# A change to a kernel

A Trainium2 kernel in raw Bass. Each change is traced through the code before it is run; then its result is given, and at the end why.

## The inputs

From the reference program:

~~~python
D_MODEL = 2048
BATCH = 1
SEQ = 256
DEPTH = 1
N_MEM = 256
D_MIX = 2 * D_MODEL
D_SSD = D_MIX // 2
D_SC = D_MIX - D_SSD
SSD_HEADDIM = 64
SSD_HEADS = D_SSD // SSD_HEADDIM
SSD_GROUPS = 4
SSD_STATE = 128
SSD_CONV = 4
SSD_CHUNK = 256
D_XBC = D_SSD + 2 * SSD_GROUPS * SSD_STATE
DT_MIN = 1e-3
DT_MAX = 1e-1
SC_CONV = 3
SC_GROUPS = 16
XA_HEADS = 4
XA_HEADDIM = 128
D_XA = XA_HEADS * XA_HEADDIM
D_FF = ((8 * D_MODEL + 3 * 256 - 1) // (3 * 256)) * 256
NORM_EPS = 1e-5
D_IN_PROJ = D_SSD + D_XBC + SSD_HEADS + 3 * D_SC
IN_SPLITS = [D_SSD,
             D_SSD + D_XBC,
             D_SSD + D_XBC + SSD_HEADS,
             D_SSD + D_XBC + SSD_HEADS + D_SC,
             D_SSD + D_XBC + SSD_HEADS + 2 * D_SC]
CHUNK = 64
Q_BLOCK = 128
HEAD_DIM = 64
N_HEADS_DIFF = D_MODEL // (4 * HEAD_DIM)
N_HEADS_SB = D_MODEL // (4 * HEAD_DIM)
N_HEADS_CH = D_MODEL // (4 * HEAD_DIM)
DIFF_WIDTH = N_HEADS_DIFF * 2 * HEAD_DIM
SB_WIDTH = N_HEADS_SB * HEAD_DIM
def setup_inputs(seed=0):
    out = dict(first_inputs(seed))
    for name, value in second_inputs(seed + 1).items():
        if name != "x":
            out[name + "_2"] = value
    return out
def setup_inputs(seed=0):
    import zlib
    import numpy as np
    out = dict(_drawn_inputs(seed))
    spreads = {}
    factors = {'d_skip': 6.176,
     'ssd_norm': 3.839,
     'sc_norm': 4.28,
     'mem_norm': 8.0,
     'norm_xa': 8.0,
     'norm_ffn': 4.111,
     'lambda_q2_2': 8.0,
     'lambda_k2_2': 7.822,
     'diff_subln_2': 2.747,
     'sb_norm_2': 2.841,
     'ch_norm_2': 2.889,
     'conv_b_2': 7.018,
     'lambda_q1_2': 64.0,
     'lambda_k1_2': 8.0,
     'ffn_norm_2': 3.43}
    for name, (base, spread) in spreads.items():
        noise = np.random.default_rng([zlib.crc32(name.encode()), seed]).standard_normal(out[name].shape)
        drawn = base * np.exp(spread * noise) if base else spread * noise
        out[name] = jnp.asarray(drawn.astype(out[name].dtype))
    for name, factor in factors.items():
        out[name] = (out[name] * factor).astype(out[name].dtype)
    return out
~~~

## The kernel

This version passes the check below. Parts that the changes do not touch are left out, as marked.

~~~python
from contextlib import ExitStack
import numpy as np
import concourse.bass as bass
from concourse import mybir
F32 = mybir.dt.float32
F32R = mybir.dt.float32r
ALU = mybir.AluOpType
ACT = mybir.ActivationFunctionType
AX = mybir.AxisListType.X
P = 128
T = 256
BLK = 128
SUB = 8 * BLK
UNIT = 2 * SUB
NRAW = 3
# ... lines 16 to 29 left out
    _o += _w
# ... lines 31 to 36 stand in the diff
        out[name] = (at, w)
        at += w
    return out, at
C1OFF, NC1 = offsets(C1)
C2OFF, NC2 = offsets(C2)
UNITS = [("w_in", 89), ("w_out", 32), ("w_q", 4), ("w_k", 4), ("w_v", 4), ("w_o", 4), ("ffn", 132),
         ("w_qkv_2", 48), ("w_o_2", 16), ("ffn_2", 132)]
class Engine:
    def __init__(self, sem):
        self.sem, self.n, self.todo = sem, 0, []
    def __call__(self, fn, *waits, sig=True):
        if sig:
            self.n += 1
        self.todo.append((waits, fn, self.sem if sig else None))
        return (self.sem, self.n)
    def dma(self, out, in_, sem, *waits):
        self.todo.append((waits, lambda e: e.dma_start(out, in_).then_inc(sem, 16), None))
    def play(self, e):
        seen = {}
        for waits, fn, sem in self.todo:
            need = {}
            for s, v in waits:
# ... lines 59 to 66 left out
            if sem is not None:
                ins.then_inc(sem, 1)
class Pool:
    def __init__(self, bufs):
        self.free = [(b, ()) for b in bufs]
    def get(self):
        return self.free.pop(0)
    def put(self, buf, *toks):
        self.free.append((buf, toks))
# ... lines 76 to 79 left out
        self.free = ()
# ... lines 81 to 84 left out
def build(nc, d, out):
    ctx = ExitStack()
    with ctx:
        def sb(name, shape, dt=F32):
            return ctx.enter_context(nc.sbuf_tensor(name, shape, dt))
        def sem(name):
            return ctx.enter_context(nc.semaphore(name))
# ... lines 92 to 94 left out
        X = sb("X", [P, 16 * T])
        H = Operand(sb("H", [P, 2, 16 * T], F32R))
# ... lines 97 to 99 left out
        AR = sb("AR", [P, 17152])
        PS = ctx.enter_context(nc.psum_tensor("PS", [P, 8, 512], F32))
        pe, act, dve, pool, sp = (Engine(sem(n)) for n in ("s_pe", "s_act", "s_dve", "s_pool", "s_sp"))
        s_w = [sem(f"s_w{i}") for i in range(NRAW)]
        s_x = [sem(f"s_x{i}") for i in range(4)]
        s_c, s_v, s_m, s_c2, s_g, s_h, s_out = (sem(n) for n in ("s_c", "s_v", "s_m", "s_c2", "s_g", "s_h", "s_out"))
# ... lines 106 to 111 left out
        SM = AR[:, g1:g1 + 512]
# ... lines 113 to 120 left out
        ident, tri = cst("ident"), cst("tri")
# ... lines 122 to 129 stand in the diff
        hi_tok, lo_tok, done = {}, {}, {}
        state = {"load": 0, "split": 0, "blk": 0}
        def load():
# ... lines 133 to 137 left out
            waits = (lo_tok[2 * (u - NRAW) + 1],) if u >= NRAW else ()
            sp.dma(raw[:, u % NRAW, :], d[name][i], s_w[u % NRAW], *waits)
        def split():
# ... lines 141 to 151 left out
                            hi_tok[s], landed, *used)
# ... lines 153 to 166 stand in the diff
        def mm(out_, l, r, start, stop, *waits, sig=False):
            return pe(lambda e: e.matmul(out_, l, r, start=start, stop=stop), *waits, sig=sig)
        def block(width, outs, pairs, first, last, waits):
            b = state["blk"]
            s, o = b // 8, (b % 8) * BLK
            state["blk"] = b + width
            ws = (hi_tok[s], lo_tok[s]) + tuple(waits)
# ... lines 174 to 176 left out
            for n, (out_, (xh, xl)) in enumerate(zip(outs, pairs)):
                ops = [(wh, xh), (wh, xl), (wl, xh)] if width == 1 else [(xh, wh), (xl, wh), (xh, wl)]
                for i, (l, r) in enumerate(ops):
                    sig = i == 2 and n == len(outs) - 1 and (end or last)
                    tok = mm(out_, l, r, first and i == 0, last and i == 2, *(ws if n == i == 0 else ()), sig=sig)
# ... lines 182 to 187 stand in the diff
            bank, free = acc.get()
            for m in range(n):
                for k in range(K):
                    tok = block(1, [bank[:, m * T:(m + 1) * T]], [(op.hi(k0 + k), op.lo(k0 + k))], k == 0, k == K - 1,
                                op.tok[k0 + k] + (free if k == 0 else ()))
            return bank, tok
# ... lines 194 to 200 left out
        def halves(op, k, n, src, *waits):
            hi, lo = op.hi(k, n), op.lo(k, n)
            a = act(lambda e: e.activation(hi, src, ACT.Copy), *waits, *op.free)
            b = dve(lambda e: e.tensor_tensor(lo, src, hi.bitcast(F32), ALU.subtract), a, *waits, *op.free)
# ... lines 205 to 207 left out
        def root(dst, ms, scale, eps, *waits):
            a = act(lambda e: e.activation(dst, ms, ACT.Ln, bias=eps, scale=scale), *waits)
            return a, act(lambda e: e.activation(dst, dst, ACT.Exp, scale=-0.5), a)
        class Sum:
# ... lines 212 to 214 left out
            def add(self, src, *waits):
                if self.tok is None:
                    self.tok = act(lambda e: e.activation(self.buf, src, ACT.Square), *waits, *self.w)
                    return self.tok
                q, w = tmp.get()
                a = act(lambda e: e.activation(q, src, ACT.Square), *waits, *w)
                self.tok = pool(lambda e: e.tensor_tensor(self.buf, self.buf, q, ALU.add), a, self.tok)
                tmp.put(q, self.tok)
                return a
# ... lines 224 to 231 stand in the diff
                t = mm(bank[:, 0:T], ones, s.buf[:, T:2 * T], False, True, sig=True)
                if self.cols is not None:
                    for i in range(2):
                        mm(bank[:, T + i:T + i + 1], s.buf[:, i * P:(i + 1) * P], ones[:, 0:1], True, False)
                        t = mm(bank[:, T + i:T + i + 1], s.buf[:, T + i * P:T + (i + 1) * P], ones[:, 0:1], False, True,
                               sig=True)
                    root(self.cols, bank[:, T:T + 2], 1.0 / 2048, self.eps, t)
                a, self.ok = root(self.r, bank[:, 0:T], 1.0 / 2048, self.eps, t, *self.free)
                misc.put(bank, a)
                tmp.put(s.buf, t)
# ... lines 242 to 249 left out
        def times(dst, src, r, *waits):
            return dve(lambda e: e.tensor_tensor(two(dst), two(src), both(r), ALU.mult), *waits)
        def gained(op, k, src, gain, *waits):
            hi, lo, g = op.hi(k), op.lo(k), col(gain, k) if isinstance(gain, str) else gain[:, k:k + 1]
            a = act(lambda e: e.activation(hi, src, ACT.Copy, scale=g), *waits, *op.free)
            b = dve(lambda e: e.scalar_tensor_tensor(lo, src, g, hi.bitcast(F32), ALU.mult, ALU.subtract), a, *waits, *op.free)
# ... lines 256 to 260 left out
        for _ in range(NRAW):
            load()
        C_OK, V_OK = (s_c, 16), (s_v, 16)
        dve(None, V_OK, sig=False)
        act(None, V_OK, sig=False)
# ... lines 266 to 275 left out
        RN, RSQ, RN2 = AR[:, 16896:17152], SM[:, 224:480], SM[:, 224:480]
        sx = Sum()
        nx = Norm(sx, col("eps5"), RN)
        def first_squares():
            for k in range(0, 16, 2):
                sx.add(xt(k, 2), (s_x[k // 4], 16))
# ... lines 282 to 293 stand in the diff
            last = w[width - 1]()
            if bias is None:
                t = dve(lambda e: e.tensor_scalar(dst[:, 0:T], src[:, 0:T], last, None, ALU.mult), *waits)
            else:
                t = dve(lambda e: e.tensor_scalar(dst[:, 0:T], src[:, 0:T], last, bias, ALU.mult, ALU.add), *waits)
            for sh in range(1, width):
                wi = w[width - 1 - sh]()
                t = dve(lambda e, sh=sh, wi=wi: e.scalar_tensor_tensor(
                    dst[:, sh:T], src[:, 0:T - sh], wi, dst[:, sh:T], ALU.mult, ALU.add), t)
            return t
# ... lines 304 to 310 stand in the diff
            misc.put(bank, a1)
            for i in range(2):
                c = dve(lambda e, i=i: e.scalar_tensor_tensor(
                    v[:, i * T:(i + 1) * T], v[:, i * T:(i + 1) * T], col("sc_norm", 2 * j + i), q[:, i * T:(i + 1) * T],
                    ALU.mult, ALU.mult), rt, vt)
            tmp.put(q, c)
            tmp.put(v, halves(Y, 2 * j, 2, v, c))
# ... lines 318 to 328 stand in the diff
            for i in range(2):
                vt = conv(v[:, i * T:(i + 1) * T], u[:, i * T:(i + 1) * T],
                          lambda n, i=i, j=j: col("sc_conv_w", n * 16 + 2 * j + i), None, (c,) + w, 3)
            tmp.put(u, vt)
            vt = times(v, v, RN, vt)
# ... lines 334 to 340 stand in the diff
            t = times(u, bank, RN, t, *w)
            acc.put(bank, t)
# ... lines 343 to 347 left out
            a = act(lambda e: e.activation(dst if dst is not None else q, q, ACT.Silu), ct, *waits)
            if dst is not None:
                tmp.put(q, a)
            return q, a
        for i in range(4):
            _, bc_tok = xbc(16 + 2 * i, Z[:, i * 512:(i + 1) * 512], None)
# ... lines 354 to 359 stand in the diff
                t = mm(bank[:, 256:384], BM[:, g * T + 128:(g + 1) * T], CM_[:, g * T + 128:(g + 1) * T], True, True, sig=True)
# ... lines 361 to 367 stand in the diff
        arow = SM[:, 128:160]
        adt = SM[:, 160:224]
        ssd_ready = []
        def dt_task():
# ... lines 372 to 374 left out
            c = dve(lambda e: e.tensor_tensor(xv, bdt[0:32, 0:T], RN[0:32, :], ALU.mult), tdt, *w, *w2)
            acc.put(bdt, c)
            c = dve(lambda e: e.tensor_scalar(xv, xv, col("dt_bias")[0:32, :], None, ALU.add), c)
            a = act(lambda e: e.activation(ab, xv, ACT.Abs), c)
# ... lines 379 to 385 stand in the diff
            c = dve(lambda e: e.tensor_scalar(mk, u1, 0.0, None, ALU.is_equal), c, *wm)
            k1 = dve(lambda e: e.tensor_tensor(u1, u1, mk, ALU.add), c)
            k2 = dve(lambda e: e.tensor_tensor(ab, ab, mk, ALU.add), c)
            k3 = dve(lambda e: e.reciprocal(rc, u1), k1)
# ... lines 390 to 396 stand in the diff
                        k6, *f)
# ... lines 398 to 405 left out
                                                                 arow, ALU.mult, ALU.mult), c, ar)
# ... lines 407 to 413 stand in the diff
            t = mm(bank[:, 32:64], tri[:, 0:128], adt[:, 32:64], False, True, sig=True)
# ... lines 415 to 424 stand in the diff
                    tt = pe(lambda e, t=t, i=i: e.transpose(bank[:, t * T + i * P:t * T + (i + 1) * P],
                                                              q[:, i * T + t * P:i * T + (t + 1) * P], ident), a, *f)
            dst = XS.rearrange("p (t n) -> p t n", t=2)[:, :, j * T:(j + 1) * T]
            xs_tok[j] = act(lambda e: e.activation(dst, bank.rearrange("p (t n) -> p t n", t=2), ACT.Copy), tt)
            misc.put(bank, xs_tok[j])
# ... lines 430 to 447 stand in the diff
                bank, f = misc.get()
                w0 = [ADT[:, 2 * p, h:h + 1].to_broadcast([P, P]) for p in range(2)]
                w1 = [ADT[:, 2 * p + 1, h:h + 1].to_broadcast([P, P]) for p in range(2)]
                mm(bank[:, 0:384], w0[0], TRIr, True, False, *ssd_ready, *f)
# ... lines 452 to 464 left out
                c0 = dve(lambda e, h=h, E=E, cb=cb: e.scalar_tensor_tensor(
                    E[:, 0:256], cb[:, 0:256], dtT[:, h:h + 1], E[:, 0:256], ALU.mult, ALU.mult), a0, cb_tok[g])
                c1_ = dve(lambda e, h=h, E=E, cb=cb: e.scalar_tensor_tensor(
                    E[:, 256:384], cb[:, 256:384], dtT[:, 32 + h:33 + h], E[:, 256:384], ALU.mult, ALU.mult), a1)
                for o, cc in ((0, c0), (256, c1_)):
# ... lines 470 to 476 stand in the diff
                mm(o, XS[:, 64 * h:64 * h + 64], E[:, 0:256], True, False, c, xs_tok[h // 4], *f)
                t = mm(o[:, 128:256], XS[:, 2048 + 64 * h:2048 + 64 * h + 64], E[:, 256:384], False, True, sig=True)
                tmp.put(E, t)
# ... lines 480 to 487 stand in the diff
            for p in range(2):
# ... lines 489 to 495 stand in the diff
            r = qs[0][:, 0:T]
# ... lines 497 to 503 stand in the diff
                    c = dve(lambda e, k=k: e.scalar_tensor_tensor(
                        Z[:, k * T:(k + 1) * T], Z[:, k * T:(k + 1) * T], col("ssd_norm", k), r, ALU.mult, ALU.mult),
                        rt, z_tok[k])
# ... lines 507 to 517 stand in the diff
            if op is not None:
                for i in range(2):
                    gained(op, 2 * j + i, xt(2 * j + i), gain, c)
            if s is not None:
# ... lines 522 to 525 left out
        Y.free = (t,)
        drain()
# ... lines 528 to 532 left out
        def mem_squares():
            for k in range(0, 16, 2):
                sm.add(XS[:, k * T:(k + 2) * T], (s_m, 16))
                if k % 4:
                    yield
            yield from nm.task()
        def mem_operand():
            for k in range(16):
# ... lines 541 to 547 stand in the diff
            residual(bank, t, j, sx, Y, "norm_xa")
# ... lines 549 to 556 stand in the diff
            dst = QT[:, j * 512:(j + 1) * 512]
            q_tok = dve(lambda e, bank=bank, dst=dst: e.scalar_tensor_tensor(
                two(dst), two(bank), 128.0 ** -0.5, both(RN), ALU.mult, ALU.mult), t, need(nx), *z_end)
            acc.put(bank, q_tok)
        Y.free = (t,)
        drain()
# ... lines 563 to 569 left out
        def xa_head(h):
            st = stat[:, 8 * h:8 * h + 8]
            bank, f = misc.get()
            for t in range(2):
                tt = mm(bank[:, t * T:(t + 1) * T], QT[:, h * T + t * P:h * T + (t + 1) * P], KT[:, h * T:(h + 1) * T],
                        True, True, q_tok, k_tok, *f, sig=t == 1)
            c = dve(lambda e: e.tensor_reduce(st[:, 0:2], bank.rearrange("p (t n) -> p t n", t=2), AX, ALU.max, negate=True), tt)
            Pb, w = tmp.get()
            for t in range(2):
                a = act(lambda e, t=t: e.activation(Pb[:, t * T:(t + 1) * T], bank[:, t * T:(t + 1) * T], ACT.Exp,
                                                     bias=st[:, t:t + 1], accum_out=st[:, 2 + t:3 + t]), c, *w)
            misc.put(bank, a)
            c = dve(lambda e: e.reciprocal(st[:, 4:6], st[:, 2:4]), a)
# ... lines 583 to 589 stand in the diff
                    tt = pe(lambda e, m=m, t=t: e.transpose(bank[:, m * T + t * P:m * T + (t + 1) * P],
                                                              Pb[:, t * T + m * P:t * T + (m + 1) * P], ident), cn, *f)
            PT, w = tmp.get()
# ... lines 593 to 599 stand in the diff
            for m in range(2):
                tt = mm(bank[:, 0:T], VM[:, m * 512 + h * P:m * 512 + (h + 1) * P], PT[:, m * T:(m + 1) * T],
                        m == 0, m == 1, a, *v_tok, *f, sig=m == 1)
# ... lines 603 to 609 stand in the diff
                v_tok.append(act(lambda e, j=j, m=m, b=banks[m]: e.activation(
                    VM[:, m * 512 + j * T:m * 512 + (j + 1) * T], b[:, 0:T], ACT.Copy, scale=mcol[:, m:m + 1]), t, nm.ok))
                acc.put(banks[m], v_tok[-1])
        H.free = (t,)
# ... lines 614 to 619 stand in the diff
            residual(bank, t, j, sx, H, "norm_ffn")
        Y.free = (t,)
# ... lines 622 to 628 stand in the diff
                    q, w = tmp.get()
                    tg = times(q, bg, RN, tg, need(n), *w)
                    acc.put(bg, tg)
# ... lines 632 to 652 left out
        g12 = SM[:, 480:496]
        g12_tok = dve(lambda e: e.tensor_tensor(g12, vec[:, VOFF["norm_final"][0]:VOFF["norm_final"][0] + 16],
                                                vec[:, VOFF["attn_norm_2"][0]:VOFF["attn_norm_2"][0] + 16], ALU.mult))
        act(None, g12_tok, sig=False)
        dve(None, g12_tok, sig=False)
# ... lines 658 to 665 stand in the diff
        n1 = Norm(sx, col("eps5"), RN, SM[:, 496:498])
        s2 = Sum()
        n2 = Norm(s2, col("eps6"), RN2, SM[:, 498:500])
        rr = []
        def middle():
            yield from n1.task()
            for k in range(16):
                c = dve(lambda e, k=k: e.scalar_tensor_tensor(xt(k), xt(k), col("norm_final", k), RN, ALU.mult, ALU.mult),
                        n1.ok, *H.tok[k])
                if k % 2:
# ... lines 676 to 685 stand in the diff
        lam = SM[:, 0:16]
        lv = k2("lam")
        Dr, MCr = CR[:, 0:384], CR[:, 384:448]
        dr_tok = dve(lambda e: e.tensor_copy(Dr, k2("dist")))
        mc_tok = dve(lambda e: e.tensor_copy(MCr, k2("mc")))
# ... lines 691 to 702 left out
        c = dve(lambda e: e.reciprocal(lam[:, 7:8], lam[:, 6:7]), c)
        c0 = dve(lambda e: e.tensor_tensor(lam[:, 8:9], lam[:, 5:6], lam[:, 7:8], ALU.mult), c)
        c1_ = dve(lambda e: e.tensor_tensor(lam[:, 9:10], lam[:, 7:8], lam[:, 7:8], ALU.mult), c)
# ... lines 706 to 711 stand in the diff
        g8 = G_row[0:8, :]
        act.dma(g8[:, 127:319], d["rel"], s_g, *gw)
        c = dve(lambda e: e.tensor_copy(g8[:, 0:127], g8[:, 127:128].to_broadcast([8, 127])), (s_g, 16), *gw)
# ... lines 715 to 717 left out
        act.dma(scratch, g8, s_g, c)
        hank_src = bass.AP(tensor=scratch.tensor, offset=0, ap=[[1, P], [512, 8], [1, 256]])
        tmp.put(G_row, (s_g, 32))
        QA, KA, VA = AR[:, 0:2048], AR[:, 2048:4096], AR[:, 4096:6144]
# ... lines 722 to 737 stand in the diff
                    a = act(lambda e, j=j, m=m, b=banks[m]: e.activation(
# ... lines 739 to 750 stand in the diff
            misc.put(bank, a1)
            yield
# ... lines 753 to 755 left out
        def turn(Wb, wt):
# ... lines 757 to 759 left out
            WT, w = tmp.get()
            a = act(lambda e: e.activation(WT[:, 0:384], bank[:, 0:384], ACT.Copy), tt, *w)
            misc.put(bank, a)
# ... lines 763 to 776 stand in the diff
                    cm = dve(lambda e, o=o, n=n, i=i, bank=bank, c=c: e.tensor_reduce(
                        st[:, 2 * c + i:2 * c + i + 1], bank[:, o:o + n], AX, ALU.max, negate=True), tt)
                Pb, w = tmp.get()
                for o, n, i in ((0, 128, 0), (128, 256, 1)):
                    a = act(lambda e, o=o, n=n, i=i, bank=bank, c=c, Pb=Pb: e.activation(
                        Pb[:, o:o + n], bank[:, o:o + n], ACT.Exp, bias=st[:, 2 * c + i:2 * c + i + 1],
# ... lines 783 to 787 left out
            r0 = dve(lambda e: e.tensor_scalar(st[:, 8:10], st[:, 8:10], inv, None, ALU.mult), r, *lam_ok)
            r1 = dve(lambda e: e.tensor_scalar(st[:, 10:12], st[:, 10:12], nlam, None, ALU.mult), r)
            for o, n, i in ((0, 128, 0), (128, 256, 1)):
                m = dve(lambda e, o=o, n=n, i=i: e.tensor_scalar(Ps[1][:, o:o + n], Ps[1][:, o:o + n],
                                                                 st[:, 10 + i:11 + i], None, ALU.mult), r1)
# ... lines 793 to 803 stand in the diff
            yield from scaled(bank, tt, ones, 1.0 / 128, eps_a, gain_a, h, *lam_ok)
# ... lines 805 to 814 stand in the diff
            o_bank = None
# ... lines 816 to 822 stand in the diff
                q, w2 = tmp.get()
                z_, q_ = z[:, 0:384], q[:, 0:384]
                zc = dve(lambda e, bank=bank, z_=z_: e.tensor_tensor(z_, bank[:, 0:384], CMk, ALU.mult), tt, *w)
                misc.put(bank, zc)
                a = act(lambda e, z_=z_, q_=q_: e.activation(q_, z_, ACT.Abs), zc, *w2)
                a = act(lambda e, q_=q_: e.activation(q_, q_, ACT.Exp, scale=-1.0), a)
# ... lines 829 to 835 stand in the diff
                tt = mm(bank[:, 256:384], TRI2, q[:, 256:384], True, True, sig=True)
                tmp.put(q, tt)
                c = dve(lambda e, bank=bank, z_=z_: e.tensor_tensor(z_, bank[:, 0:384], z_, ALU.add), tt)
# ... lines 839 to 851 stand in the diff
        def band_pair(i):
# ... lines 853 to 863 stand in the diff
                tt = mm(bank[:, 320:384], Ir, MCr, False, True, sig=True)
                for o, n, k in ((0, 128, 0), (128, 256, 1)):
                    cm = dve(lambda e, o=o, n=n, k=k, bank=bank, st=st: e.tensor_reduce(
                        st[:, k:k + 1], bank[:, o:o + n], AX, ALU.max, negate=True), tt)
                Pb, w = tmp.get()
                for o, n, k in ((0, 128, 0), (128, 256, 1)):
                    a = act(lambda e, o=o, n=n, k=k, bank=bank, Pb=Pb, st=st: e.activation(
                        Pb[:, o:o + n], bank[:, o:o + n], ACT.Exp, bias=st[:, k:k + 1], accum_out=st[:, 2 + k:3 + k]), cm, *w)
                misc.put(bank, a)
                r = dve(lambda e, st=st: e.reciprocal(st[:, 4:6], st[:, 2:4]), a)
# ... lines 874 to 897 stand in the diff
        drain()
        sx = Sum()
        for j in range(8):
            bank, t = mtiles(Y, 8, 2, 8)
            residual(bank, t, j, sx, H, "ffn_norm_2")
        Y.free = (t,)
        sx = ffn(True, col("eps6"), None, None)
        outs = 0
        nx = Norm(sx, col("eps6"), RN)
        for _ in nx.task():
# ... lines 908 to 913 left out
        sp(None, (s_out, outs), (s_g, 32), (s_h, 16), sig=False)
        assert state["blk"] == 16 * len(order), (state, len(order))
        with nc.Block() as blk:
            @blk.sync
            def _(e):
                sp.play(e)
            @blk.scalar
            def _(e):
                act.play(e)
            @blk.vector
            def _(e):
                dve.play(e)
            @blk.gpsimd
            def _(e):
                pool.play(e)
            @blk.tensor
            def _(e):
# ... lines 931 to 951 left out
def layout(a):
    f = np.float32
    w = a["w_in"][0]
    z, xs, bc = w[:, 0:2048], w[:, 2048:4096], w[:, 4096:5120]
    dt = np.concatenate([w[:, 5120:5152], np.zeros((2048, 96), f)], axis=1)
    su, sb_, sc = w[:, 5152:7200], w[:, 7200:9248], w[:, 9248:11296]
# ... lines 958 to 1017 left out
~~~

## The check

Each version is built for the chip and then run in the instruction-level simulator with its race detector on. The run must end, and the outputs must be finite and agree with the reference within bounds. A version can fail by a data race, a semaphore race, a deadlock, NaN or inf, wrong values, a read of memory that it has not written, or a refusal by the build. The simulator fills memory that was never written with NaN and refuses most reads of bytes that still belong to an earlier tile.

## Change 1, to the kernel above

~~~diff
--- before.py
+++ after.py
@@ -31,6 +31,7 @@
 NVEC = _o
 C1 = [("ident", 128), ("tri", 384), ("mneg", 128)]
 C2 = [("bd", 128), ("tri2", 128), ("flip", 128), ("nm", 384), ("cm", 384), ("dist", 384), ("mc", 64), ("lam", 256)]
+C2_KEPT = 1152
 def offsets(table):
     out, at = {}, 0
     for name, w in table:
@@ -122,8 +123,8 @@
         ones = tri[:, 128:256]
         TRIr, MNr, Ir = CR[:, 0:384], CR[:, 384:512], CR[:, 512:640]
         sI = [CR[:, 640 + 128 * i:768 + 128 * i] for i in range(2)]
-        acc = Pool([PS[:, i, :] for i in range(4)])
-        misc = Pool([PS[:, i, :] for i in range(4, 8)])
+        acc = Pool([PS[:, i, :] for i in range(3)])
+        misc = Pool([PS[:, i, :] for i in range(3, 8)])
         tmp = Pool(list(g_bufs))
         order = [(name, i) for name, n in UNITS for i in range(n)]
         n_sub = 2 * len(order)
@@ -153,14 +154,23 @@
             if s % 2:
                 load()
         active, queue = [], []
-        def step(width=2):
-            while queue and len(active) < width:
-                active.append(queue.pop(0))
-            for g in list(active):
+        room = [2]
+        def holding(n, task):
+            return n, task
+        def step(width=4):
+            while queue and len(active) < width and queue[0][0] <= room[0]:
+                n, g = queue.pop(0)
+                room[0] -= n
+                active.append((n, g))
+            for n, g in list(active):
                 try:
                     next(g)
                 except StopIteration:
-                    active.remove(g)
+                    active.remove((n, g))
+                    room[0] += n
+        def pause(n):
+            for _ in range(n):
+                yield
         def drain():
             while queue or active:
                 step()
@@ -182,6 +192,7 @@
             if end:
                 done[s] = tok
                 split()
+            if (b + width) % 4 == 0:
                 step()
             return tok
         def mtiles(op, K, n=2, k0=0):
@@ -224,8 +235,8 @@
         class Norm:
             def __init__(self, s, eps, r, cols=None, free=()):
                 self.s, self.eps, self.r, self.cols, self.free, self.ok = s, eps, r, cols, free, None
-            def task(self):
-                yield
+            def task(self, lag=4):
+                yield from pause(lag)
                 s = self.s
                 bank, f = misc.get()
                 mm(bank[:, 0:T], ones, s.buf[:, 0:T], True, False, s.tok, *f)
@@ -282,12 +293,13 @@
                 if k % 4:
                     yield
             pe(None, cr2, C_OK, sig=False)
-            yield from nx.task()
-        queue.append(first_squares())
+            yield from nx.task(6)
+        queue.append(holding(1, first_squares()))
         rsq = []
         mix = [AR[:, o:o + 512] for o in range(9728, G0, 512)]
         for b in mix:
             tmp.put(b)
+        room[0] += 4
         Z, XS, CB = AR[:, 0:4096], AR[:, 4096:8192], AR[:, 8192:9728]
         def conv(dst, src, taps, bias, waits, width):
             w = [lambda i=i: taps(i) for i in range(width)]
@@ -304,7 +316,7 @@
         def sc_norm(j, v, vt):
             q, w = tmp.get()
             a = act(lambda e: e.activation(q, v, ACT.Square), vt, *w)
-            yield
+            yield from pause(4)
             bank, f = misc.get()
             t = mm(bank, ones, q, True, True, a, *f, sig=True)
             a1, rt = root(q, bank, 1.0 / 128, col("eps5"), t)
@@ -318,11 +330,11 @@
         for j in range(8):
             bu, tu = mtiles(H, 16)
             u, w = tmp.get()
+            bc, tc = mtiles(H, 16)
             if j == 0:
                 rsq.append(dve(lambda e: e.tensor_tensor(RSQ, RN, RN, ALU.mult), need(nx)))
             a = times(u, bu, RSQ, tu, rsq[0], *w)
             acc.put(bu, a)
-            bc, tc = mtiles(H, 16)
             c = dve(lambda e, u=u, bc=bc: e.tensor_tensor(u, bc, u, ALU.mult), tc, a)
             acc.put(bc, c)
             v, w = tmp.get()
@@ -334,7 +346,7 @@
             bb, tb = mtiles(H, 16)
             vt = dve(lambda e, v=v, bb=bb: e.tensor_tensor(v, bb, v, ALU.mult), tb, vt)
             acc.put(bb, vt)
-            queue.append(sc_norm(j, v, vt))
+            queue.append(holding(1, sc_norm(j, v, vt)))
         def xbc(i0, dst, ready, *waits):
             bank, t = mtiles(H, 16)
             u, w = tmp.get()
@@ -354,6 +366,7 @@
         BM, CM_ = Z[:, 0:1024], Z[:, 1024:2048]
         cb_tok = [None] * 4
         def cb_task():
+            yield from pause(4)
             for g in range(4):
                 bank, f = misc.get()
                 mm(bank[:, 0:256], BM[:, g * T:g * T + 128], CM_[:, g * T:(g + 1) * T], True, True, bc_tok, *f)
@@ -361,7 +374,7 @@
                 cb_tok[g] = act(lambda e, g=g, bank=bank: e.activation(CB[:, g * 384:(g + 1) * 384], bank[:, 0:384], ACT.Copy), t)
                 misc.put(bank, cb_tok[g])
                 yield
-        queue.append(cb_task())
+        queue.append(holding(0, cb_task()))
         bdt, tdt = mtiles(H, 16, 1)
         dtT = SM[:, 0:64]
         nacs = SM[:, 64:128]
@@ -379,7 +392,7 @@
             a = act(lambda e: e.activation(e1, ab, ACT.Exp, scale=-1.0), a)
             c1_ = dve(lambda e: e.tensor_scalar(u1, e1, 1.0, None, ALU.add), a)
             a = act(lambda e: e.activation(ab, u1, ACT.Ln), c1_)
-            yield
+            yield from pause(2)
             c = dve(lambda e: e.tensor_scalar(u1, u1, -1.0, None, ALU.add), a)
             m, wm = tmp.get()
             mk, rc = m[0:32, 0:T], m[0:32, T:2 * T]
@@ -390,7 +403,7 @@
             k4 = dve(lambda e: e.tensor_tensor(ab, ab, e1, ALU.mult), k2)
             k5 = dve(lambda e: e.tensor_tensor(ab, ab, rc, ALU.mult), k3, k4)
             k6 = dve(lambda e: e.scalar_tensor_tensor(xv, xv, 0.0, ab, ALU.max, ALU.add), k5)
-            yield
+            yield from pause(4)
             bank, f = misc.get()
             for t in range(2):
                 tt = pe(lambda e, t=t: e.transpose(bank[:, t * 32:(t + 1) * 32], xv[:, t * P:(t + 1) * P], ident[0:32, 0:32]),
@@ -407,7 +420,7 @@
             h = dve(lambda e: e.tensor_copy(ADT[:, 0:2, :], adt), c2)
             l = dve(lambda e: e.tensor_tensor(ADT[:, 2:4, :], adt, ADT[:, 0:2, :].bitcast(F32).rearrange("p a b -> p (a b)"),
                                               ALU.subtract), h)
-            yield
+            yield from pause(3)
             bank, f = misc.get()
             mm(bank[:, 0:32], tri[:, 0:128], adt[:, 0:32], True, True, c2, *f)
             mm(bank[:, 32:64], ones, adt[:, 0:32], True, False)
@@ -415,10 +428,10 @@
             c = dve(lambda e: e.tensor_scalar(nacs, bank[:, 0:64], -1.0, None, ALU.mult), t)
             misc.put(bank, c)
             ssd_ready.extend([c, l])
-        queue.append(dt_task())
+        queue.append(holding(3, dt_task()))
         xs_tok = [None] * 8
         def xs_task(j, q, a):
-            yield
+            yield from pause(5)
             bank, f = misc.get()
             for t in range(2):
                 for i in range(2):
@@ -430,18 +443,13 @@
             tmp.put(q, tt)
         for j in range(8):
             q, a = xbc(2 * j, None, None)
-            queue.append(xs_task(j, q, a))
-        drain()
+            queue.append(holding(0, xs_task(j, q, a)))
+        while None in cb_tok:
+            step()
         z_tok = [None] * 16
-        for j in range(8):
-            bank, t = mtiles(H, 16)
-            zj = Z[:, j * 512:(j + 1) * 512]
-            c = times(zj, bank, RN, t, *cb_tok)
-            acc.put(bank, c)
-            a = act(lambda e, zj=zj: e.activation(zj, zj, ACT.Silu), c)
-            z_tok[2 * j] = z_tok[2 * j + 1] = a
-        H.free = (t,)
         def ssd_pair(i):
+            while len(ssd_ready) < 2 or xs_tok[i // 2] is None:
+                yield
             es = []
             for h in (2 * i, 2 * i + 1):
                 g = h // 8
@@ -470,7 +478,9 @@
                     c = dve(lambda e, h=h, E=E, o=o: e.scalar_tensor_tensor(
                         E[:, o:o + 128], ident, col("d_skip", h), E[:, o:o + 128], ALU.mult, ALU.add), cc)
                 es.append((h, E, c))
-            yield
+            yield from pause(6)
+            while z_tok[i] is None:
+                yield
             bank, f = misc.get()
             for h, E, c in es:
                 o = bank[64 * (h % 2):64 * (h % 2) + 64, 0:T]
@@ -480,8 +490,9 @@
             zt = Z[:, i * T:(i + 1) * T]
             z_tok[i] = dve(lambda e: e.tensor_tensor(zt, bank[:, 0:T], zt, ALU.mult), t, z_tok[i])
             misc.put(bank, z_tok[i])
+            pair_done[i] = True
         def ssd_group(g):
-            while any(z_tok[i] in z_silu for i in range(4 * g, 4 * g + 4)):
+            while not all(pair_done[4 * g:4 * g + 4]) or not z_all:
                 yield
             zs = [Z[:, (4 * g + 2 * p) * T:(4 * g + 2 * p + 2) * T] for p in range(2)]
             qs = []
@@ -489,7 +500,7 @@
                 q, w = tmp.get()
                 a = act(lambda e, p=p, q=q: e.activation(q, zs[p], ACT.Square), z_tok[4 * g + 2 * p], z_tok[4 * g + 2 * p + 1], *w)
                 qs.append(q)
-            yield
+            yield from pause(4)
             bank, f = misc.get()
             for n in range(4):
                 t = mm(bank[:, 0:T], ones, qs[n // 2][:, (n % 2) * T:(n % 2 + 1) * T], n == 0, n == 3, a, *f, sig=n == 3)
@@ -497,7 +508,7 @@
             a1, rt = root(r, bank[:, 0:T], 1.0 / 512, col("eps5"), t)
             misc.put(bank, a1)
             tmp.put(qs[1], t)
-            yield
+            yield from pause(2)
             for p in range(2):
                 for i in range(2):
                     k = 4 * g + 2 * p + i
@@ -507,11 +518,20 @@
                 last = halves(H, 4 * g + 2 * p, 2, zs[p], c)
             tmp.put(qs[0], c)
             z_end.append(last)
-        z_silu, z_end = set(z_tok), []
+        pair_done, z_all, z_end = [False] * 16, [], []
         for g in range(4):
             for i in range(4):
-                queue.append(ssd_pair(4 * g + i))
-            queue.append(ssd_group(g))
+                queue.append(holding(2, ssd_pair(4 * g + i)))
+            queue.append(holding(2, ssd_group(g)))
+        for j in range(8):
+            bank, t = mtiles(H, 16)
+            zj = Z[:, j * 512:(j + 1) * 512]
+            c = times(zj, bank, RN, t, *cb_tok)
+            acc.put(bank, c)
+            a = act(lambda e, zj=zj: e.activation(zj, zj, ACT.Silu), c)
+            z_tok[2 * j] = z_tok[2 * j + 1] = a
+        H.free = (t,)
+        z_all.append(t)
         def residual(bank, t, j, s=None, op=None, gain=None):
             c = dve(lambda e: e.tensor_tensor(xt(2 * j, 2), xt(2 * j, 2), bank, ALU.add), t)
             acc.put(bank, c)
@@ -541,7 +561,7 @@
                 gained(H, k, XS[:, k * T:(k + 1) * T], "mem_norm", (s_m, 16))
                 if k % 2:
                     yield
-        queue.append(mem_squares())
+        queue.append(holding(1, mem_squares()))
         sx = Sum()
         for j in range(8):
             bank, t = mtiles(H, 16)
@@ -549,8 +569,8 @@
         H.free = (t,)
         drain()
         nx = Norm(sx, col("eps5"), RN)
-        queue.append(nx.task())
-        queue.append(mem_operand())
+        queue.append(holding(0, nx.task()))
+        queue.append(holding(0, mem_operand()))
         KT, VM, QT = Z[:, 0:1024], Z[:, 1024:2048], Z[:, 2048:3072]
         for j in range(2):
             bank, t = mtiles(Y, 16)
@@ -583,7 +603,7 @@
             for t in range(2):
                 cn = dve(lambda e, t=t: e.tensor_scalar(Pb[:, t * T:(t + 1) * T], Pb[:, t * T:(t + 1) * T],
                                                         st[:, 4 + t:5 + t], None, ALU.mult), c)
-            yield
+            yield from pause(5)
             bank, f = misc.get()
             for m in range(2):
                 for t in range(2):
@@ -593,7 +613,7 @@
             a = act(lambda e: e.activation(PT, bank, ACT.Copy), tt, *w)
             misc.put(bank, a)
             tmp.put(Pb, tt)
-            yield
+            yield from pause(2)
             while len(v_tok) < 4:
                 yield
             bank, f = misc.get()
@@ -603,7 +623,7 @@
             tmp.put(PT, tt)
             misc.put(bank, halves(Y, h, 1, bank[:, 0:T], tt))
         for h in range(4):
-            queue.append(xa_head(h))
+            queue.append(holding(2, xa_head(h)))
         for j in range(2):
             banks, t = rows(H)
             for m in range(2):
@@ -614,6 +634,7 @@
         drain()
         c2_free = [t for b, toks in tmp.free if any(b is m for m in mix) for t in toks]
         tmp.free = [x for x in tmp.free if not any(x[0] is m for m in mix)]
+        room[0] -= 5
         sx = Sum()
         for j in range(8):
             bank, t = mtiles(Y, 4)
@@ -622,7 +643,7 @@
         def ffn(conv2, eps, op, gain):
             s = None
             n = Norm(sx, eps, RN)
-            queue.append(n.task())
+            queue.append(holding(0, n.task(5)))
             for a0, a1 in PARTS:
                 for j in range(a0, a1, 2):
                     bg, tg = mtiles(H, 16)
@@ -658,8 +679,6 @@
         sx = ffn(False, col("eps5"), H, g12)
         c2 = AR[:, 9216:9216 + NC2]
         act.dma(c2, d["c2"], s_c2, *c2_free)
-        for o in (9216 + NC2, 9216 + NC2 + 512):
-            tmp.put(AR[:, o:o + 512])
         def k2(name):
             o, w = C2OFF[name]
             return c2[:, o:o + w]
@@ -676,10 +695,10 @@
                     s2.add(xt(k - 1, 2), c)
                 if k % 4 == 3:
                     yield
-            yield from n2.task()
+            yield from n2.task(5)
             c = dve(lambda e: e.tensor_tensor(RN, RN, RN2, ALU.mult), n2.ok, c)
             rr.append(dve(lambda e: e.tensor_tensor(SM[:, 496:498], SM[:, 496:498], SM[:, 498:500], ALU.mult), c))
-        queue.append(middle())
+        queue.append(holding(1, middle()))
         C2_OK = (s_c2, 16)
         pe(None, C2_OK, sig=False)
         dve(None, C2_OK, sig=False)
@@ -706,6 +725,10 @@
         c1_ = dve(lambda e: e.tensor_scalar(lam[:, 9:10], lam[:, 9:10], 1e-5, None, ALU.mult), c1_)
         c2_ = dve(lambda e: e.tensor_scalar(lam[:, 10:11], col("diff_subln_2"), 1.0 - (0.8 - 0.6), None, ALU.mult))
         lam_ok = (c0, c1_, c2_)
+        for i in range(3):
+            o = 9216 + C2_KEPT + 512 * i
+            tmp.put(AR[:, o:o + 512], dr_tok, mc_tok, lam_ok[1])
+        room[0] += 5
         inv, nlam, eps_a, gain_a = lam[:, 7:8], lam[:, 8:9], lam[:, 9:10], lam[:, 10:11]
         base = 9216
         G_row, gw = tmp.get()
@@ -722,16 +745,23 @@
         QB, KB, VB = AR[:, 6144:7168], AR[:, 7168:8192], AR[:, 8192:9216]
         QC, KC, VC = AR[:, 0:1024], AR[:, 1024:2048], AR[:, 2048:3072]
         HK = AR[:, 3072:5120]
-        def qkv(dq, dk, dv, n, *waits):
-            toks = []
-            for dst, sc in ((dq, 0.125), (dk, 1.0)):
-                for j in range(n // 2):
-                    bank, t = mtiles(H, 16)
-                    while not rr:
-                        step()
+        def qk(dq, dk, n, *waits):
+            todo = [(dst, sc, j) for dst, sc in ((dq, 0.125), (dk, 1.0)) for j in range(n // 2)]
+            late = 0 if rr else 2
+            banks = []
+            for i, (dst, sc, j) in enumerate(todo):
+                banks.append(mtiles(H, 16))
+                if i < late:
+                    continue
+                while not rr:
+                    step()
+                for dst, sc, j in todo[0:i + 1] if i == late else [todo[i]]:
+                    bank, t = banks.pop(0)
                     b_ = dve(lambda e, j=j, bank=bank, dst=dst, sc=sc: e.scalar_tensor_tensor(
                         two(dst[:, j * 512:(j + 1) * 512]), two(bank), sc, both(RN), ALU.mult, ALU.mult), t, rr[0], *waits)
                     acc.put(bank, b_)
+            return b_, t
+        def values(dv, n, *waits):
             for j in range(n // 2):
                 banks, t = rows(H)
                 for m in range(2):
@@ -739,12 +769,12 @@
                         dv[:, m * n * P + j * T:m * n * P + (j + 1) * T], b[:, 0:T], ACT.Copy,
                         scale=SM[:, 496 + m:497 + m]), t, rr[0], *waits)
                     acc.put(banks[m], a)
-            return (b_, a), t
-        a_tok, t = qkv(QA, KA, VA, 8)
+            return a, t
+        a_tok, t = qk(QA, KA, 8)
         def scaled(o_bank, tt, mat, scale, eps, gain, tile, *waits):
             q, w = tmp.get()
             a = act(lambda e: e.activation(q[:, 0:T], o_bank[:, 0:T], ACT.Square), tt, *w, *waits)
-            yield
+            yield from pause(2)
             bank, f = misc.get()
             t = mm(bank[:, 0:T], mat, q[:, 0:T], True, True, a, *f, sig=True)
             a1, rt = root(q[:, T:2 * T], bank[:, 0:T], scale, eps, t)
@@ -763,14 +793,14 @@
             tmp.put(Wb, tt)
             return WT, a
         def diff_head(h):
-            st = SM[:, 32 + 16 * (h % 4):48 + 16 * (h % 4)]
+            st = SM[:, 16 + 16 * h:32 + 16 * h]
             si = dve(lambda e: e.tensor_scalar(sI[h % 2], ident, 2.0 ** -(h + 1), None, ALU.mult), *si_free[h % 2])
             Ps = []
             for c in range(2):
                 bank, f = misc.get()
                 lo_, hi_ = 64 * c, 64 * c + 64
                 mm(bank[:, 0:384], sI[h % 2], Dr, True, False, si, dr_tok, *f)
-                mm(bank[:, 0:128], QA[lo_:hi_, h * T:h * T + 128], KA[lo_:hi_, h * T:h * T + 128], False, False, *a_tok)
+                mm(bank[:, 0:128], QA[lo_:hi_, h * T:h * T + 128], KA[lo_:hi_, h * T:h * T + 128], False, False, a_tok)
                 tt = mm(bank[:, 128:384], QA[lo_:hi_, h * T + 128:(h + 1) * T], KA[lo_:hi_, h * T:(h + 1) * T],
                         False, True, sig=True)
                 for o, n, i in ((0, 128, 0), (128, 256, 1)):
@@ -793,11 +823,13 @@
                 wt = dve(lambda e, o=o, n=n, i=i: e.scalar_tensor_tensor(
                     Ps[0][:, o:o + n], Ps[0][:, o:o + n], st[:, 8 + i:9 + i], Ps[1][:, o:o + n], ALU.mult, ALU.add), m, r0)
             tmp.put(Ps[1], wt)
-            yield
+            yield from pause(7)
             WT, a = turn(Ps[0], wt)
-            yield
-            bank, f = misc.get()
-            mm(bank[:, 0:T], VA[:, h * P:(h + 1) * P], WT[:, 0:256], True, False, a, *a_tok, *f)
+            yield from pause(2)
+            while not av_tok:
+                yield
+            bank, f = misc.get()
+            mm(bank[:, 0:T], VA[:, h * P:(h + 1) * P], WT[:, 0:256], True, False, a, av_tok[0], *f)
             tt = mm(bank[:, 128:256], VA[:, 1024 + h * P:1024 + (h + 1) * P], WT[:, 256:384], False, True, sig=True)
             tmp.put(WT, tt)
             pv_tok.append(tt)
@@ -805,10 +837,13 @@
         si_free = [(cr2,), (cr2,)]
         pv_tok = []
         for h in range(8):
-            queue.append(diff_head(h))
-        b_tok, t = qkv(QB, KB, VB, 4)
+            queue.append(holding(2, diff_head(h)))
+        av_tok = []
+        av_tok.append(values(VA, 8)[0])
+        b_tok, t = qk(QB, KB, 4)
+        bv_tok, t = values(VB, 4)
         drain()
-        hk = [pv_tok[-1], pv_tok[-2], (s_g, 32)]
+        hk = [*pv_tok, (s_g, 32)]
         act.dma(HK.rearrange("p (h n) -> p h n", h=8), hank_src, s_h, *hk)
         NM, CMk, TRI2, BD, J = k2("nm"), k2("cm"), k2("tri2"), k2("bd"), k2("flip")
         def stick_pair(i):
@@ -816,7 +851,7 @@
             for h in (2 * i, 2 * i + 1):
                 lo_, hi_ = 64 * (h % 2), 64 * (h % 2) + 64
                 bank, f = misc.get()
-                mm(bank[:, 0:256], KB[lo_:hi_, i * T:i * T + 128], QB[lo_:hi_, i * T:(i + 1) * T], True, True, *b_tok, *f)
+                mm(bank[:, 0:256], KB[lo_:hi_, i * T:i * T + 128], QB[lo_:hi_, i * T:(i + 1) * T], True, True, b_tok, *f)
                 tt = mm(bank[:, 256:384], KB[lo_:hi_, i * T + 128:(i + 1) * T], QB[lo_:hi_, i * T + 128:(i + 1) * T],
                         True, True, sig=True)
                 z, w = tmp.get()
@@ -829,7 +864,7 @@
                 a = act(lambda e, q_=q_: e.activation(q_, q_, ACT.Ln, bias=1.0), a)
                 c = dve(lambda e, z_=z_, q_=q_: e.scalar_tensor_tensor(q_, z_, 0.0, q_, ALU.max, ALU.add), a)
                 c = dve(lambda e, q_=q_: e.tensor_tensor(q_, q_, NM, ALU.mult), c)
-                yield
+                yield from pause(4)
                 bank, f = misc.get()
                 mm(bank[:, 0:256], TRI2, q[:, 0:256], True, False, c, *f)
                 mm(bank[:, 128:256], ones, q[:, 256:384], False, True)
@@ -839,13 +874,13 @@
                 misc.put(bank, c)
                 a = act(lambda e, z_=z_: e.activation(z_, z_, ACT.Exp), c)
                 c = dve(lambda e, z_=z_: e.tensor_tensor(z_, z_, CMk, ALU.mult), a)
-                yield
+                yield from pause(3)
                 if o_bank is None:
                     o_bank, f = misc.get()
                 else:
                     f = ()
                 o = o_bank[lo_:hi_, 0:T]
-                mm(o, VB[:, h * 64:h * 64 + 64], z[:, 0:256], True, False, c, *f)
+                mm(o, VB[:, h * 64:h * 64 + 64], z[:, 0:256], True, False, c, bv_tok, *f)
                 tt = mm(o[:, 128:256], VB[:, 512 + h * 64:512 + h * 64 + 64], z[:, 256:384], False, True, sig=True)
                 tmp.put(z, tt)
             yield from scaled(o_bank, tt, BD, 1.0 / 64, col("eps6"), col("sb_norm_2", i), 8 + i)
@@ -853,11 +888,11 @@
             o_bank = None
             for h in (2 * i, 2 * i + 1):
                 lo_, hi_ = 64 * (h % 2), 64 * (h % 2) + 64
-                st = SM[:, 96 + 16 * (h % 4):112 + 16 * (h % 4)]
+                st = SM[:, 96 + 16 * h:112 + 16 * h]
                 bank, f = misc.get()
                 hk_ = HK[:, h * T:(h + 1) * T]
                 mm(bank[:, 0:128], J, hk_[:, 128:256], True, False, (s_h, 16), *f)
-                mm(bank[:, 0:128], QC[lo_:hi_, i * T:i * T + 128], KC[lo_:hi_, i * T:i * T + 128], False, False, *c_tok)
+                mm(bank[:, 0:128], QC[lo_:hi_, i * T:i * T + 128], KC[lo_:hi_, i * T:i * T + 128], False, False, c_tok)
                 mm(bank[:, 64:128], Ir, MCr, False, True, mc_tok)
                 mm(bank[:, 128:384], J, hk_, True, False)
                 mm(bank[:, 128:384], QC[lo_:hi_, i * T + 128:(i + 1) * T], KC[lo_:hi_, i * T:(i + 1) * T], False, False)
@@ -874,24 +909,25 @@
                 for o, n, k in ((0, 128, 0), (128, 256, 1)):
                     wt = dve(lambda e, o=o, n=n, k=k, Pb=Pb, st=st: e.tensor_scalar(
                         Pb[:, o:o + n], Pb[:, o:o + n], st[:, 4 + k:5 + k], None, ALU.mult), r)
-                yield
+                yield from pause(5)
                 WT, a = turn(Pb, wt)
-                yield
+                yield from pause(2)
                 if o_bank is None:
                     o_bank, f = misc.get()
                 else:
                     f = ()
                 o = o_bank[lo_:hi_, 0:T]
-                mm(o, VC[:, h * 64:h * 64 + 64], WT[:, 0:256], True, False, a, *f)
+                mm(o, VC[:, h * 64:h * 64 + 64], WT[:, 0:256], True, False, a, cv_tok, *f)
                 tt = mm(o[:, 128:256], VC[:, 512 + h * 64:512 + h * 64 + 64], WT[:, 256:384], False, True, sig=True)
                 tmp.put(WT, tt)
             yield from scaled(o_bank, tt, BD, 1.0 / 64, col("eps6"), col("ch_norm_2", i), 12 + i)
         for i in range(4):
-            queue.append(stick_pair(i))
-        c_tok, t = qkv(QC, KC, VC, 4, *pv_tok[-2:])
+            queue.append(holding(2, stick_pair(i)))
+        c_tok, t = qk(QC, KC, 4, *pv_tok)
+        cv_tok, t = values(VC, 4, *pv_tok)
         H.free = (t,)
         for i in range(4):
-            queue.append(band_pair(i))
+            queue.append(holding(2, band_pair(i)))
         for j in range(8):
             bank, t = mtiles(Y, 8)
             residual(bank, t, j)
~~~

### Trace

1. Diff, in order.
- `C2_KEPT = 1152`: how much of c2 stays in AR.
- `acc` drops from 4 to 3 PSUM banks (0-2); `misc` grows from 4 to 5 (3-7).
- `step` gets width 4, `room` and `holding`; `pause` is added; stepping happens every 4 blocks.
- Norm, sc_norm, cb, dt, xs, ssd, xa, diff, stick and band tasks: longer pauses and declared holdings.
- SC loop: `bc` tiles are formed before `bu` is released.
- A full `drain()` before z becomes a wait for `cb_tok`; SSD tasks are queued before the z loop, with `pair_done` and `z_all`.
- `room` changes by +4, -5, +5; the c2-side tmp buffers go from two to three and are put later.
- `qkv` is split into `qk` and `values`; `st` slices of SM become one per head; `hk` takes all of `pv_tok`.

2. Do the new tmp buffers cover live constants? Offsets in c2: bd 0, tri2 128, flip 256, nm 384, cm 768, dist 1152, mc 1536, lam 1600, end 1856. Kept names end exactly at 1152. The buffers start at AR 10368, 10880 and 11392, ending at 11904; the old pair reached 12096. They overlay dist, mc and lam. Dist and mc are read by the copies `dr_tok` and `mc_tok`. The lam reads (partly left out) feed the chain ending in `lam_ok[1]` on the same vector semaphore. `tmp.put(AR[:, o:o + 512], dr_tok, mc_tok, lam_ok[1])` carries these. They also follow the vector wait on `C2_OK`, so the c2 load is done. Later code takes only nm, cm, tri2, bd and flip. Closed.

3. Can stepping inside an accumulation break a token? `sig` holds for `end or last`. `tok` is local, `done[s] = tok` is set only under `end`, and `step()` follows. A task's matmuls land in misc banks, so the open group's bank bits stay untouched: the Trainium skill's PSUM page limits a start's clearing to its own bank and quadrants. Row blocks advance by 2 from an even count, so multiples of 4 are met.

4. Acc with three banks. SC holds bu and bc (2), puts both, then takes bb. `bdt` stays held until `dt_task` starts while xbc uses one. FFN visibly puts the gate bank once `times` has read it. `rows` is used with two banks and both are put. In `qk` with `late = 2`: i=0 and i=1 append and continue, i=2 makes three banks, then `while not rr: step()`. The flush covers `todo[0:3]` with three pops, in matching order. At i=3 one is taken and one popped. Three is exactly enough. `middle` uses misc, so it can finish while acc is full.

5. Room and tmp. Free buffers in the mixer are the mix buffers from 9728 up to `G0` and the g_bufs. Room starts at 2, becomes 6, then 1 after the mix buffers leave, then 6. `middle` needs 1 and room is at least 1, so it can start. Heads hold 2 each, so three run: 6 buffers. A diff head has Ps[0] and Ps[1], then Ps[0] and WT during `turn`, then one; never three. Stick has z and q; band has Pb and WT. The attention phase has three extra buffers plus g_bufs, and the main stream takes no tmp there. The exact g_bufs count is left out. G_row is fetched when only `sx` is visibly outstanding, because tasks advance only in steps.

6. Misc with five banks. Three stick or band pairs each keep one `o_bank` across pauses, plus one transient score, turn or norm bank: 4 of 5. SSD pairs get and put within one segment. Closed by the 6/2 limit.

7. Can the early SSD queue stall? FIFO: xs tasks stand ahead of pairs. A pair yields until `ssd_ready` has 2 entries and `xs_tok[i // 2]` is set; for heads 2i and 2i+1, h//4 = i//2. It next waits for `z_tok[i]`, set by the z loop at j=i//2. Groups 0, 1, 2 may take all 6 of room while waiting on `z_all`, blocking pairs 12-15. The z loop itself never waits for a task, so it reaches `z_all.append(t)`; group 0 then proceeds, frees 2, and the rest run in the Y loop or in `drain()`. No cycle.

8. Does a group write H while z matmuls read it? `halves(H, ...)` evaluates `*op.free` at emission. `H.free = (t,)` precedes `z_all.append(t)`, and the group tests `not z_all`. Closed. Z against the B/C reads: `times(zj, bank, RN, t, *cb_tok)` runs after `while None in cb_tok`. The pair's product in Z waits for `z_tok[i]`, the Silu. The group needs `all(pair_done...)`, so it squares the products. `z_end` is complete at the later drain.

9. The removed drain also covered sc_norm before `mtiles(Y, 16)` reads `op.tok`. Those tasks were queued before cb and take about five steps; eight xbc calls and the z loop give 64 steps each. They are emitted in time. Small dt tensors: pair matmuls wait `*ssd_ready`, and the scalar and vector reads follow through those.

10. Three diff heads share two `sI`. Head h+2 rewrites `sI[h%2]` after `si_free[h%2]`. The update is not printed. Everything from `yield from pause(7)` to the head's end is printed without it, so it can only sit in the lines before the pause, in the same unbroken segment as the matmuls. Head h therefore sets it before head h+2 starts.

11. `st`: diff uses SM 16 to 144, band 96 to 224. RN2 starts at 224, g12 at 480, columns at 496, lam ends at 16. Band heads start after the drain. Three pairs in flight would have shared a slice under `h % 4`; with eight separate slices they do not.

12. Tokens and order. `a_tok`, `b_tok`, `c_tok` are single tuples and are passed unstarred. V reads wait `av_tok[0]`, `bv_tok`, `cv_tok`. A diff head yields on `while not av_tok`, and main appends without a drain between. Each returned token is the last on an engine the skill calls strict FIFO for ScalarE and VectorE. Weight order stays Q, K, V per family and z last in w_in. HK covers parts of KA and VA: `[*pv_tok, (s_g, 32)]` names all eight heads, as do the QC, KC and VC writes. `s_g`: the scratch DMA waits `c`, itself after 16, so 32 has one meaning.

13. Weighing: no fault follows from the printed lines. The riskiest new access is the tmp buffers over dist, mc and lam, closed by their three put tokens; next is the early group's write of H, closed by `z_all`. What remains open is the left-out buffer count. The forecast is a pass.

Verdict before the run: it passes the check (chance of passing: 86 in 100).

### Result

The version failed with a data race.

~~~text
PsumBankConflict: PSUM bank conflict (core 0): DVE READ(PS) and the earlier PE WRITE(PS) both use PSUM bank 6, partitions 0-31, and nothing orders them: the earlier instruction is PE instruction #6607 and engine DVE is only synchronized with PE instructions through #6605.
Prior Instruction I-17214 :  PE Matmult out=[dt.float32@PS_set+3328:[[4096, 128], [1, 256]]] in=[dt.float32@AR_set+256:[[17152, 128], [1, 256]], dt.float32@AR_set+2432:[[17152, 128], [1, 128]]] start_tensor_calc=True stop_tensor_calc=True tile_size=(128, 128) tile_position=(0, 0)  update:S[s_pe]++1
Current Instruction I-6232 : DVE TensorReduce wait:S[s_pe]>=379 out=[dt.float32@AR_set+13668:[[17152, 128], [1, 2]]] in=[dt.float32@PS_set+3072:[[4096, 128], [256, 2], [1, 256]]] op=AluOpType.max axis=AxisListType.X negate=True  update:S[s_dve]++1
~~~

## Trying a fix

The vector reduce reads PS+3072, bank 6, and is ordered only through PE #6605. PE #6607 writes PS+3328 from AR+256 (KT) and AR+2432 (QT): the t=1 scores of head 1. `Engine` stores its lambdas until `play`, so an unbound `bank` in `xa_head` means the head's third `misc.get()`. With four banks and two heads, gets 1 and 5 returned one bank, hiding this. Five banks and three heads (room 6) take banks x, x+1, x+2, then x+3, x+4, x, then x+1: head 0's third is head 1's first. The misc resize and wider `step` set it off. Each lambda must name its own bank; default arguments do that. `dt_task` rebinds `bank` likewise; renaming its second bank also suits the left-out readers, likely late-bound.

~~~diff
--- before.py
+++ after.py
@@ -422,10 +422,10 @@
                                               ALU.subtract), h)
             yield from pause(3)
-            bank, f = misc.get()
-            mm(bank[:, 0:32], tri[:, 0:128], adt[:, 0:32], True, True, c2, *f)
-            mm(bank[:, 32:64], ones, adt[:, 0:32], True, False)
-            t = mm(bank[:, 32:64], tri[:, 0:128], adt[:, 32:64], False, True, sig=True)
-            c = dve(lambda e: e.tensor_scalar(nacs, bank[:, 0:64], -1.0, None, ALU.mult), t)
-            misc.put(bank, c)
+            nbank, f = misc.get()
+            mm(nbank[:, 0:32], tri[:, 0:128], adt[:, 0:32], True, True, c2, *f)
+            mm(nbank[:, 32:64], ones, adt[:, 0:32], True, False)
+            t = mm(nbank[:, 32:64], tri[:, 0:128], adt[:, 32:64], False, True, sig=True)
+            c = dve(lambda e: e.tensor_scalar(nacs, nbank[:, 0:64], -1.0, None, ALU.mult), t)
+            misc.put(nbank, c)
             ssd_ready.extend([c, l])
         queue.append(holding(3, dt_task()))
@@ -594,8 +594,8 @@
                 tt = mm(bank[:, t * T:(t + 1) * T], QT[:, h * T + t * P:h * T + (t + 1) * P], KT[:, h * T:(h + 1) * T],
                         True, True, q_tok, k_tok, *f, sig=t == 1)
-            c = dve(lambda e: e.tensor_reduce(st[:, 0:2], bank.rearrange("p (t n) -> p t n", t=2), AX, ALU.max, negate=True), tt)
+            c = dve(lambda e, bank=bank: e.tensor_reduce(st[:, 0:2], bank.rearrange("p (t n) -> p t n", t=2), AX, ALU.max, negate=True), tt)
             Pb, w = tmp.get()
             for t in range(2):
-                a = act(lambda e, t=t: e.activation(Pb[:, t * T:(t + 1) * T], bank[:, t * T:(t + 1) * T], ACT.Exp,
+                a = act(lambda e, t=t, bank=bank: e.activation(Pb[:, t * T:(t + 1) * T], bank[:, t * T:(t + 1) * T], ACT.Exp,
                                                      bias=st[:, t:t + 1], accum_out=st[:, 2 + t:3 + t]), c, *w)
             misc.put(bank, a)
@@ -608,8 +608,8 @@
             for m in range(2):
                 for t in range(2):
-                    tt = pe(lambda e, m=m, t=t: e.transpose(bank[:, m * T + t * P:m * T + (t + 1) * P],
+                    tt = pe(lambda e, m=m, t=t, bank=bank: e.transpose(bank[:, m * T + t * P:m * T + (t + 1) * P],
                                                               Pb[:, t * T + m * P:t * T + (m + 1) * P], ident), cn, *f)
             PT, w = tmp.get()
-            a = act(lambda e: e.activation(PT, bank, ACT.Copy), tt, *w)
+            a = act(lambda e, bank=bank: e.activation(PT, bank, ACT.Copy), tt, *w)
             misc.put(bank, a)
             tmp.put(Pb, tt)
~~~

Every score, exponential, transpose and copy in `xa_head` now uses the bank whose free tokens its matmuls waited for, and whose release follows its readers. The patch changes no wait, pool count or emission order, so the build's buffer totals stand. In `dt_task` the first bank keeps its name for the left-out readers. The other printed multi-bank tasks bind their bank or pass it as an argument. The remaining risk is a later fault that this race hid, in the attention phases. Chance of passing: 84 in 100.

The patched version passed the check.

The run confirms the cause for `xa_head` and shows no second fault; the patched version was not run on a chip. The patch cures it, adds no wait and gives up nothing. The `dt_task` rename was not tested alone, and its readers were a guess at left-out lines. The forecast says the other multi-bank tasks "bind their bank or pass it"; the product in `ssd_pair` leaves `bank` free, harmlessly, after the last get.

## Why change 1 failed

The rule comes from the code: `Engine.__call__` stores the lambda, and a free name resolves when `play` calls it, whereas `mm` takes its output slice at the call. Before the change, two heads over four FIFO banks gave s0, s1, t0, t1, o0, so the late name still meant the bank that held the scores.

A chip would be harmed: the Trainium skill's PSUM page gives a collision error and wrong data where the two accesses overlap in time, and the bank read is not the one that head 0's scores were written to anyway.

The trace in hindsight. No step visited the stored lambdas. Step 6 counted banks, "Closed by the 6/2 limit", and assumed that each instruction uses the bank its task held when the instruction was emitted. Bank supply was enough; bank identity was not. `self.todo.append((waits, fn, self.sem if sig else None))`, beside `lambda e: e.tensor_reduce(st[:, 0:2], bank.rearrange(` and the later `bank, f = misc.get()`, showed the gap. Step 5 even noted that three heads run.

Step 9 likewise passed the dt task on tokens alone: its transpose lambda also leaves `bank` free and a second get follows, so its target can differ from the bank it acquired. The failing run stopped at `xa_head` and reported nothing there; the patched version renames the second bank. Step 13 is false where it says that "no fault follows from the printed lines": all of the lines above are printed. It named tmp overlays and H as the riskiest accesses and missed the PSUM reads. Step 5 also counts only `sx` as outstanding at the `G_row` fetch, although `s2 = Sum()` stands before it; `add` uses `self.buf` without taking it, so the left-out constructor likely does. The failure does not turn on that count.

To carry over. When a change alters how many buffers rotate or how generator tasks interleave or take them, and instructions are stored as lambdas, check each lambda for a free name that is rebound later. Then compare the buffer it resolves to with the one its producer wrote.
